# A change to a kernel

A Trainium2 kernel in Tile. Each change is traced through the code before it is run; then its result is given, and at the end why.

## The inputs

From the reference program:

~~~python
D_MODEL = 2048
BATCH = 1
SEQ = 256
DEPTH = 2
CHUNK = 64
EPS = 1e-6
HG_HEADS = 8
HG_DK = 128
HG_DV = 128
HG_WIDTH = HG_HEADS * HG_DV
HG_COLS = (HG_HEADS * HG_DK, HG_HEADS * HG_DK, HG_WIDTH, HG_WIDTH)
RW_HEADS = 16
RW_N = 64
RW_WIDTH = RW_HEADS * RW_N
RW_DECAY_LORA = 64
RW_AAA_LORA = 64
RW_GATE_LORA = 160
RW_GN_EPS = 64e-5
RW_COLS = (RW_WIDTH, RW_WIDTH, RW_WIDTH, RW_DECAY_LORA, RW_AAA_LORA, RW_GATE_LORA)
ML_HEADS = 4
ML_DQK = 128
ML_DV = 256
ML_GATE_CAP = 15.0
ML_COLS = (ML_HEADS * ML_DQK, ML_HEADS * ML_DQK, ML_HEADS * ML_DV, ML_HEADS, ML_HEADS, ML_HEADS * ML_DV)
MB_HEADS = 16
MB_HEADDIM = 64
MB_D_INNER = MB_HEADS * MB_HEADDIM
MB_D_STATE = 128
MB_GROUPS = 2
MB_CONV = 4
MB_XBC = MB_D_INNER + 2 * MB_GROUPS * MB_D_STATE
MB_COLS = (MB_D_INNER, MB_XBC, MB_HEADS)
E_IN_EVEN = sum(HG_COLS) + sum(RW_COLS)
E_IN_ODD = sum(ML_COLS) + sum(MB_COLS)
MIX_WIDTH_EVEN = HG_WIDTH + RW_WIDTH
MIX_WIDTH_ODD = ML_HEADS * ML_DV + MB_D_INNER
~~~

The reference program's inputs, by name, type and shape:

~~~text
x: float32 [1, 256, 2048]
norm_mix: float32 [2, 2048]
norm_ffn: float32 [2, 2048]
norm_final: float32 [2048]
w_in_even: float32 [1, 2048, 7456]
w_out_even: float32 [1, 2048, 2048]
hg_lb_table: float32 [2, 1024]
hg_norm: float32 [1, 1024]
rw_mu: float32 [1, 3360]
rw_w0: float32 [1, 1024]
rw_w2: float32 [1, 64, 1024]
rw_a0: float32 [1, 1024]
rw_a2: float32 [1, 64, 1024]
rw_g2: float32 [1, 160, 1024]
rw_k_k: float32 [1, 1024]
rw_k_a: float32 [1, 1024]
rw_r_k: float32 [1, 16, 64]
rw_ln_w: float32 [1, 1024]
rw_ln_b: float32 [1, 1024]
w_in_odd: float32 [1, 2048, 5656]
w_out_odd: float32 [1, 2048, 2048]
ml_i_bias: float32 [1, 4]
ml_f_bias: float32 [1, 4]
ml_norm: float32 [1, 1024]
mb_conv_w: float32 [1, 4, 1536]
mb_conv_b: float32 [1, 1536]
mb_dt_bias: float32 [1, 16]
mb_A_log: float32 [1, 16]
mb_D: float32 [1, 16]
mb_norm: float32 [1, 1024]
ffn_w_up: float32 [2, 2048, 11264]
ffn_w_down: float32 [2, 5632, 2048]
~~~

## The kernel

This version passes the check below. Parts that the changes do not touch are left out, as marked.

~~~python
import math
from contextlib import ExitStack
import numpy as np
import concourse.bacc as bacc
import concourse.bass as bass
import concourse.tile as tile
from concourse import bass_utils, mybir
from concourse.masks import make_identity
from concourse._compat import with_exitstack
F32 = mybir.dt.float32
F32R = mybir.dt.float32r
U32 = mybir.dt.uint32
# ... lines 13 to 15 left out
PSUM = bass.MemoryType.PSUM
P = 128
S = 256
D = 2048
KT = D // P
DFF = 5632
WK = 2
FWK = 2
# ... lines 24 to 30 stand in the diff
               b=10, B=11, bt=11, K=12, kt=12, Bg=13, X32=13, Y32=13.5, Kg=14, y=14)
QUAD_COL = dict(inv=0, gap=8, sm=16, var=24, z=32, tmp=96, sh=160, rhs0=544, rhs1=672, st1=800, st2=928, st3=1056,
# ... lines 33 to 38 stand in the diff
HG_F = 1024
HG_I = 2048
HG_G = 3072
RW0 = 4096
RW_L = RW0 + 3072
# ... lines 44 to 49 left out
class Arena:
    def __init__(self, *tiles):
        self.tiles, self.used = list(tiles), 0
        self.tile = self.tiles.pop(0)
    def take(self, shape):
        n = math.prod(shape[1:])
        if self.used + n > self.tile.shape[1]:
            self.tile, self.used = self.tiles.pop(0), 0
        v = self.tile[0:shape[0], self.used:self.used + n]
# ... lines 59 to 64 stand in the diff
        self.n = 0
        ep = lambda *x, **k: ctx.enter_context(tc.tile_pool(*x, **k))
        self.const = Arena(self.t(ep(name="const", bufs=1), [P, 1344], "const"))
        self.act_pool = ep(name="act", bufs=10)
        self.wp = ep(name="wts", bufs=2)
        self.small = self.stage = ep(name="small", bufs=2)
# ... lines 71 to 77 stand in the diff
        return pool.tile(shape, dt, tag=tag, name=f"{tag}_{self.n}", **kw)
    def bank(self):
        return self.t(self.pm, [P, 512], "m")
    def mul(self, out, a, b):
        self.nc.vector.tensor_tensor(out=out, in0=a, in1=b, op=ALU.mult)
# ... lines 83 to 86 left out
    def stt(self, out, a, s, b, op0, op1):
        self.nc.vector.scalar_tensor_tensor(out=out, in0=a, scalar=s, in1=b, op0=op0, op1=op1)
    def ts(self, out, a, s1, op0, s2=None, op1=None):
        if op1 is None:
            self.nc.vector.tensor_scalar(out=out, in0=a, scalar1=s1, scalar2=None, op0=op0)
        else:
            self.nc.vector.tensor_scalar(out=out, in0=a, scalar1=s1, scalar2=s2, op0=op0, op1=op1)
    def act(self, out, a, f, **k):
        self.nc.scalar.activation(out=out, in_=a, func=f, **k)
# ... lines 96 to 99 left out
    def mm(self, out, lhsT, rhs, start=True, stop=True):
        self.nc.tensor.matmul(out, lhsT, rhs, start=start, stop=stop)
# ... lines 102 to 123 left out
    def even_masks(self, c):
# ... lines 125 to 131 left out
        for tl, m, n in ((self.bd, 64, 64), (self.b8, 8, 8), (self.e8, 8, 1), (self.e32, 32, 1)):
# ... lines 133 to 135 left out
        for m in (1, 2, 4, 8, 16, 32, 64):
            tl = self.t(c, [P, P], f"lev{m}")
# ... lines 138 to 142 left out
    def even_masks_2(self, c):
        nc = self.nc
        up = self.t(c, [P, P], "up2")
        def fold(tag, x, n, o=None):
            o = self.t(c, [P, n], tag) if o is None else o
            nc.vector.tensor_reduce(out=o, in_=x.rearrange("p (j n) -> p n j", n=n), axis=AX.X, op=ALU.add)
            return o
        self.upsi = self.t(c, [P, 2, 64], "upsi")
        self.up4 = self.t(c, [P, 4, 64], "up4")
        self.mul(up, self.up, self.bd)
        fold("upi", up, 64, self.upsi[:, 1])
        self.sub(up, up, self.ident)
        fold("ups", up, 64, self.upsi[:, 0])
        self.mul(up, up, self.b8)
        fold("up8", up, 64, self.up4[:, 0])
        for i, m in enumerate((8, 16, 32)):
            fold("lev", self.lev[m], 64, self.up4[:, i + 1])
        self.id8 = fold("id8", self.ident, 8)
        self.m8, self.m32 = fold("m8", self.e8, 4), fold("m32", self.e32, 2)
    def same_block(self, v, size, keep, first=0):
        nb, n = v.shape[1:]
        pat = lambda x: [[x, nb], [0, n]]
        self.nc.gpsimd.affine_select(out=v, in_=v, compare_op=ALU.is_ge, fill=0.0, base=-first,
# ... lines 166 to 172 stand in the diff
        col = self.t(self.const, [P, P], "col" + tag)
# ... lines 174 to 180 stand in the diff
        ps = self.bank()
        self.tr(ps[:, 0:P], stage)
        nc.vector.tensor_copy(out=col, in_=ps[:, 0:P])
        cols = {n: col[:, o:o + rows] for (n, _, rows, _), o in zip(parts, off.values())}
        cols["all_" + tag] = col
        return cols
    def load_columns(self):
        a = self.a
        f = lambda ap: ap.rearrange("(r c) -> r c", c=P)
        self.c = {}
        self.c.update(self.columns("a", [
            ("norm_mix", a["norm_mix"].rearrange("l (r c) -> (l r) c", c=P), 32, P),
            ("norm_ffn", a["norm_ffn"].rearrange("l (r c) -> (l r) c", c=P), 32, P),
            ("hg_norm", f(a["hg_norm"][0]), 8, P),
            ("hg_lb", a["hg_lb_table"].rearrange("l (r c) -> (l r) c", c=P), 16, P),
# ... lines 196 to 202 stand in the diff
        self.c.update(self.columns("b", [
            ("mu", f(a["rw_mu"][0, 0:3328]), 26, P),
            ("mut", a["rw_mu"][0:1, 3328:3360], 1, 32),
            ("w0", f(a["rw_w0"][0]), 8, P),
            ("a0", f(a["rw_a0"][0]), 8, P),
            ("k_k", f(a["rw_k_k"][0]), 8, P),
            ("k_a", f(a["rw_k_a"][0]), 8, P),
# ... lines 210 to 220 stand in the diff
    def weight_tiles(self):
        return [self.t(self.wp, [P, WK, 512], tag, F32 if tag == "raw" else F32R, bufs=n) for tag, n in RING.items()]
    def weights(self, src):
        n, c = src.shape[1:]
        raw, hi, lo = (t[:, :, 0:n * c] for t in self.weight_tiles())
        for i in range(n):
            self.nc.sync.dma_start(raw[:, :, i * c:(i + 1) * c], src[:, i, :].rearrange("(k p) c -> p k c", p=P))
        self.split(hi, lo, raw)
        return hi, lo
    def weights_ahead(self, src, n, pool):
        raw = self.t(pool, [P, n * WK, 512], "raw", bufs=FRAW)
        self.nc.sync.dma_start(raw, src.rearrange("(k p) c -> p k c", p=P))
        for i in range(n):
# ... lines 234 to 244 stand in the diff
                if g % (FWK * WK) == 0:
                    parts = self.weights_ahead(w[r:r + FWK * WK * P, c0:c0 + 512], FWK, pool)
                hi, lo = next(parts)
            for j in range(WK):
                xh, xl = xt(ks[g + j])
                first, last = g + j == 0, g + j == nk - 1
                for t in range(2):
                    sl = slice(t * P, (t + 1) * P)
                    self.mm(ps[t], xh[:, sl], hi[:, j, :], start=first, stop=False)
                    self.mm(ps[t], xh[:, sl], lo[:, j, :], start=False, stop=False)
                    self.mm(ps[t], xl[:, sl], hi[:, j, :], start=False, stop=last)
                    yield
        return ps
    def bulk_b(self, xt, w):
        ncol = w.shape[1] * w.shape[2]
        nb = (ncol + P - 1) // P
        ps = [self.t(self.ps, [P, 2, S], "b") for _ in range((nb + 1) // 2)]
        for g in range(0, KT, WK):
            hi, lo = self.weights(w[g * P:(g + WK) * P])
            for j in range(WK):
                xh, xl = xt(g + j)
                first, last = g + j == 0, g + j == KT - 1
                for b in range(nb):
                    n = min(P, ncol - b * P)
                    o = ps[b // 2][0:n, b % 2, :]
                    cs = slice(b * P, b * P + n)
                    self.mm(o, hi[:, j, cs], xh, start=first and b % 2 == 0, stop=False)
                    self.mm(o, hi[:, j, cs], xl, start=False, stop=False)
                    self.mm(o, lo[:, j, cs], xh, start=False, stop=last and (b % 2 == 1 or b == nb - 1))
                    if b % 2 == 1 or b == nb - 1:
                        yield
        return ps
    def flow(self, bulk, lanes, ratio):
        self.queue = {k: [] for k in lanes}
        self.active = {k: [] for k in lanes}
        self.left = {}
        rest = {}
        credit = 0.0
        while bulk is not None or self.busy():
            for k, n in lanes.items():
                q, act = self.queue[k], self.active[k]
                while q and len(act) < n:
                    act.append(q.pop(0))
                for g in list(act):
                    if rest.get(id(g)):
                        rest[id(g)] -= 1
                        continue
                    got = next(g, self)
                    if got is self:
                        act.remove(g)
                        rest.pop(id(g), None)
                    elif got:
                        rest[id(g)] = got
            credit += ratio
            while bulk is not None and (credit >= 1.0 or not self.busy()):
                credit = max(credit - 1.0, 0.0)
                if next(bulk, self) is self:
                    bulk = None
    def busy(self):
        return any(self.queue.values()) or any(self.active.values())
    def put(self, kind, group, task):
        self.left[group] = self.left.get(group, 0) + 1
        def counted():
            yield from task
            self.left[group] -= 1
        self.queue[kind].append(counted())
    def wait(self, *groups):
        while any(self.left.get(g) for g in groups):
            yield
    def run_all(self, g):
        while True:
            try:
                next(g)
            except StopIteration as e:
                return e.value
    def slot(self, dt=F32):
        return self.t(self.act_pool, [P, 8, S], "act", dt)
    def halves(self):
        return self.slot(F32R), self.slot(F32R)
    def at(self, halves):
        return lambda k: tuple(x[:, k % 8, :] for x in halves[k // 8])
# ... lines 326 to 330 left out
    def norm_stats(self, tag):
        nc = self.nc
        ss = self.t(self.small, [P, 2, 4], "ss")
        for cb in range(4):
            for t in range(2):
                junk = self.t(self.stage, [P, 512], "xs")
                self.act(junk, self.h[t][:, cb * 512:(cb + 1) * 512], AF.Square, accum_out=ss[:, t, cb:cb + 1])
        r = self.t(self.small, [P, 2], "rs")
# ... lines 339 to 356 stand in the diff
                gb = g[:, cb * 4:cb * 4 + 4].unsqueeze(2).broadcast_to([P, 4, P])
                self.mul(xs, ps.rearrange("p (j t) -> p j t", t=P), gb)
# ... lines 359 to 365 stand in the diff
            dg = self.t(self.small, [P, P], "diag")
            self.ts(dg, self.ident, rstd[:, t:t + 1], ALU.mult)
            self.mm(ps[:, t * P:(t + 1) * P], self.ones, dg)
        bc = self.t(self.small, [P, S], "rstdbc", bufs=1)
        self.nc.scalar.copy(out=bc, in_=ps[:, 0:S])
        return bc
# ... lines 372 to 378 stand in the diff
            both = self.slot(F32R)
            hi, lo = both[:, 0:4], both[:, 4:8]
# ... lines 381 to 387 stand in the diff
    def ffn(self, l):
        up, dn = self.a["ffn_w_up"][l], self.a["ffn_w_down"][l]
        xt, rstd = self.normed_t(self.c["norm_ffn"][:, l * 16:(l + 1) * 16])
        with self.tc.tile_pool(name=f"ffn{l}", bufs=2) as fp:
            for blocks in ((0, 1, 2, 3), (4, 5, 6, 7), (8, 9, 10)):
                halves = [self.halves() for _ in range((len(blocks) + 1) // 2)]
                for i, b in enumerate(blocks):
                    pg = self.run_all(self.bulk_a(xt, up, b * 512, list(range(KT)), pool=fp))
                    sg = self.t(fp, [P, 2, 512], "sg")
                    for t in range(2):
                        self.act(sg[:, t, :], pg[t], AF.Silu, scale=rstd[:, t:t + 1])
                    pu = self.run_all(self.bulk_a(xt, up, DFF + b * 512, list(range(KT)), pool=fp))
                    for t in range(2):
# ... lines 401 to 407 left out
                        sl = (slice(None), slice(o, o + 4), slice(t * P, (t + 1) * P))
                        self.split(*(v[sl] for v in halves[i // 2]), pv)
                gt = self.at(halves)
                ks = list(range(4 * len(blocks)))
                for cb in range(4):
                    ps = self.run_all(self.bulk_a(gt, dn, cb * 512, ks, rows0=blocks[0] * 512, pool=fp))
                    for t in range(2):
                        hs = self.h[t][:, cb * 512:(cb + 1) * 512]
                        self.add(hs, hs, ps[t])
    def lerp(self, out, ps, r, n=P):
# ... lines 418 to 446 stand in the diff
            q, j = divmod(p, 2)
            if j == 0:
                yield from self.wait(f"rw{q - AHEAD}")
# ... lines 450 to 503 stand in the diff
            self.nc.tensor.matmul(out[s], lhsT[s], rhs[s], start=start, stop=stop)
    def T(self, tag, shape=(P, S), bufs=2):
        return self.t(self.mx, list(shape), tag, bufs=bufs)
    def quad_tile(self, tag, shape):
        at = int(QUAD_AT[tag] * 512) if tag in QUAD_AT else QUAD + QUAD_COL[tag]
        v = self.lane[0:shape[0], at:at + math.prod(shape[1:])]
        names = "abcd"[:len(shape) - 1]
        return v.rearrange(f"p ({' '.join(names)}) -> p {' '.join(names)}", **dict(zip(names, shape[1:])))
    def rwkv_quad(self, q, r, k, v):
        nc, c = self.nc, self.c
        CM, W = (P, 8, 64), (P, 2 * S)
        T = lambda tag, shape=W: self.quad_tile(tag, shape)
        ps2 = slice(q * 2, q * 2 + 2)
        flat = lambda x: x.rearrange("p c n -> p (c n)")
        sg, aa, gate = (flat(x[:, ps2, :]) for x in (self.sg, self.aa, self.gate))
        V8 = lambda x: x.rearrange("p (c t) -> p c t", t=64)
        pairs = lambda x: x.rearrange("p (j c) t -> p j c t", j=2)
        halves = lambda x: ((q * 2 + j, x[:, j * S:(j + 1) * S]) for j in range(2))
        col = lambda n, p: c[n][:, p:p + 1]
        C4, C8 = range(4), range(8)
        by = lambda x, n: x.unsqueeze(1).broadcast_to([P, n] + list(x.shape[1:]))
        bank8 = lambda: self.bank().rearrange("p (c t) -> p c t", t=64)
        rows = [slice(h * 64, (h + 1) * 64) for h in range(2)]
        def heads(out, lhsT, rhs, cs=C8):
            for ch in cs:
                self.both(out[:, ch, :], lhsT[:, ch, :], rhs[:, ch, :])
        def turned(x, cs=C8):
            ps = bank8()
            for ch in cs:
                for s in rows:
                    self.mm(ps[s, ch, :], x[s, ch, :], self.ident[s, s])
# ... lines 535 to 541 stand in the diff
        self.stt(k2, k2, 1.0, k, ALU.add, ALU.mult)
        for p, x in halves(bon):
            js = slice((p - q * 2) * S, (p - q * 2 + 1) * S)
            self.stt(x, r[:, js], col("r_k", p), k2[:, js], ALU.mult, ALU.mult)
        yield 1
        ps = self.bank()
        for t in C4:
            self.mm(ps[:, t * 2:t * 2 + 2], sq[:, t * P:(t + 1) * P], self.bd[:, 0:P:64])
        inv = T("inv", (P, 8))
        self.ts(inv, ps[:, 0:8], 1e-24, ALU.max)
# ... lines 552 to 559 left out
        self.act(V8(E), R8, AF.Exp, scale=KAPPA)
# ... lines 561 to 566 left out
        self.act(AR, AR, AF.Exp, scale=-KAPPA)
        self.act(gap, gap, AF.Exp, scale=-KAPPA)
        ps = self.bank()
# ... lines 570 to 577 left out
        ps = self.bank()
# ... lines 579 to 584 left out
        nc.scalar.copy(out=vt, in_=turned(V8(v)))
# ... lines 586 to 599 left out
        for j in range(2):
            js = slice(j * 4, j * 4 + 4)
# ... lines 602 to 606 left out
        for j in range(2):
            js = slice(j * 4, j * 4 + 4)
# ... lines 609 to 623 left out
        for n in range(1, 7):
            w = 7 - n
            self.mul(tmp[:, :, 0:w], sh[:, n - 1, :, n + 1:8], z[:, :, n:n + 1].broadcast_to([P, 8, w]))
# ... lines 627 to 630 left out
        for n, o in (("Bg", bt), ("Kg", kt)):
            nc.scalar.copy(out=part(o), in_=part(turned(turns[n], C3)))
        yield
        X, Y, Y64 = T("X32", (P, 8, 32)), T("Y32", (P, 8, 32)), T("Y", (P, 8, 2, 32))
# ... lines 635 to 642 stand in the diff
        for i, m in enumerate((8, 16, 32)):
            yield
            ps = self.bank()[:, 0:S].rearrange("p (c n) -> p c n", n=32)
            heads(ps, M4[:, i + 1], X)
            y = T("y", (P, 8, 32))
            nc.scalar.copy(out=y, in_=ps)
            yield
            ps = self.bank()[:, 0:S].rearrange("p (c n) -> p c n", n=32)
# ... lines 651 to 661 left out
        def chunk(x, ch):
            return pairs(x)[:, :, ch, :]
        def summed(ch, *terms):
            ps = self.bank()[:, 0:P].rearrange("p (j t) -> p j t", j=2)
            for i, (lhsT, rhs) in enumerate(terms):
                for j in range(2):
                    self.both(ps[:, j, :], lhsT[:, j * 4 + ch, :], rhs(j), start=i == 0 and j == 0,
                              stop=i == len(terms) - 1 and j == 1)
            return ps
        own = lambda x, ch: lambda j: x[:, j * 4 + ch, :]
        state = lambda ch: lambda j: st[ch][:, j, :]
# ... lines 673 to 684 stand in the diff
                st[ch + 1] = T(f"st{ch + 1}", (P, 2, 64))
                if ch:
                    sd = T("sd", (P, 2, 64))
                    self.mul(sd, st[ch], gap[:, :, ch:ch + 1].broadcast_to([P, 2, 64]))
                    self.add(st[ch + 1], sd, pst)
# ... lines 690 to 692 left out
        po = bank8()
        for i in C8:
            j, ch = divmod(i, 4)
# ... lines 696 to 702 left out
        self.sub(o, po, sm.unsqueeze(2).broadcast_to(list(CM)))
# ... lines 704 to 708 left out
        yield 1
        self.mul(o, o, var.unsqueeze(2).broadcast_to(list(CM)))
        yield 1
        oc = T("oc")
# ... lines 713 to 719 stand in the diff
        nc, c, mx, T = self.nc, self.c, self.mx, self.T
        lt = c["hg_lb"]
        mxx, e0, e1, lb, oml = (self.t(self.wk, [P, 8], f"lb{i}") for i in range(5))
        nc.vector.tensor_tensor(out=mxx, in0=lt[:, 0:8], in1=lt[:, 8:16], op=ALU.max)
        self.sub(e0, lt[:, 0:8], mxx)
        self.sub(e1, lt[:, 8:16], mxx)
        self.act(e0, e0, AF.Exp)
        self.act(e1, e1, AF.Exp)
        self.add(e1, e0, e1)
# ... lines 729 to 739 stand in the diff
        vs = self.slot().rearrange("p (i t h) s -> p i t (h s)", i=2, t=2)
        self.vv, sg = vs[:, 0], vs[:, 1]
# ... lines 742 to 760 stand in the diff
        k = f
        L, en = (self.T("he", (P, 2, S), 3) for _ in range(2))
        self.act(L, f, AF.Abs)
        self.act(L, L, AF.Exp, scale=-1.0)
# ... lines 765 to 778 stand in the diff
        T = lambda tag, shape=W, bufs=1: self.T(tag, shape, bufs)
        flat = lambda x: x.rearrange("p h s -> p (h s)")
# ... lines 781 to 793 stand in the diff
            mid = V(b)[:, :, m - 1:m].broadcast_to([P, 2 * S // (2 * m), m])
            self.sub(V(e)[:, :, 0:m], mid, V(b)[:, :, 0:m])
            self.sub(V(e)[:, :, m:2 * m], V(b)[:, :, m:2 * m], mid)
            self.act(e, e, AF.Exp)
# ... lines 798 to 803 left out
        ps = self.bank()[:, 0:16].rearrange("p (a n) -> p a n", n=4)
# ... lines 805 to 808 left out
        for m in (1, 2, 4, 8, 16, 32, 64):
            nh = P // (2 * m)
            ps = self.bank()[:, 0:S].rearrange("p (a j r) -> p a j r", a=4, r=m)
            ef = flat(e)
            for a in range(4):
                half = ef.rearrange("p (j r) -> p j r", r=2 * m)[:, a * nh:(a + 1) * nh, m:2 * m]
                self.mm(ps[:, a], ef[:, a * P:(a + 1) * P], half)
            mask = self.lev[m].bitcast(U32).rearrange("p (j r) -> p j r", r=2 * m)[:, :, m:2 * m]
            nc.vector.copy_predicated(out=own.rearrange("p a (j r) -> p a j r", r=2 * m)[:, :, :, m:2 * m],
# ... lines 818 to 823 stand in the diff
                self.sub(e[:, :, lo], b[:, :, P - 1:P].broadcast_to([P, 2, P]), b[:, :, lo])
                self.act(e[:, :, hi], b[:, :, hi], AF.Exp)
                self.act(e[:, :, lo], e[:, :, lo], AF.Exp)
                self.mul(e[:, :, hi], e[:, :, hi], q[:, :, hi])
                self.mul(e[:, :, lo], e[:, :, lo], k[:, :, lo])
            yield
        ps = self.bank()[:, 0:S].rearrange("p (h t) -> p h t", t=P)
        for h in range(2):
            self.mm(ps[:, h, :], e[:, h, 0:P], e[:, h, P:S])
        cross = T("hcr", (P, 2, P))
        nc.scalar.copy(out=cross, in_=ps)
        yield
        po = self.bank().rearrange("p (h t s) -> p h t s", h=2, t=2)
# ... lines 837 to 842 left out
        sq, on = (T("he", (P, 2, 2, P), 3) for _ in range(2))
# ... lines 844 to 851 left out
        ps = self.bank().rearrange("p (h t s) -> p h t s", h=2, t=2)
# ... lines 853 to 856 left out
    def gate_consts(self):
        nc, a, c = self.nc, self.a, self.const
        self.gb = self.t(c, [80, 1], "gb")
        nc.gpsimd.memset(self.gb, 0.0)
        self.alog = self.t(c, [80, 1], "alog")
        nc.gpsimd.memset(self.alog, 0.0)
        col = lambda x: x.rearrange("o c -> c o")
        nc.sync.dma_start(self.gb[0:4], col(a["ml_i_bias"]))
        nc.sync.dma_start(self.gb[32:36], col(a["ml_f_bias"]))
        nc.sync.dma_start(self.gb[64:80], col(a["mb_dt_bias"]))
        nc.sync.dma_start(self.alog[64:80], col(a["mb_A_log"]))
        self.dcol = self.t(c, [P, 16], "dcol")
        nc.sync.dma_start(self.dcol, a["mb_D"].broadcast_to([P, 16]))
# ... lines 870 to 872 left out
        raw, hi, lo = (t.rearrange("p k c -> p (k c)")[:, 0:640].rearrange("p (k c) -> p k c", c=80)
                       for t in self.weight_tiles())
# ... lines 875 to 880 left out
    def gates(self, xt, bc, wk, rowp, cols):
        nc = self.nc
        ps = self.t(self.ps, [P, 2, S], "b")
# ... lines 884 to 893 left out
        T = lambda tag, rows=80: self.t(wk, [rows, S], tag)
# ... lines 895 to 908 left out
        self.act(e, e, AF.Exp, scale=-1.0)
# ... lines 910 to 927 left out
        lf, m, F = T("lf", 4), T("m", 4), T("F", 4)
# ... lines 929 to 945 left out
        ar = rowp[64:80]
# ... lines 947 to 952 left out
        ps = self.bank()
# ... lines 954 to 956 left out
        self.rows = [self.t(self.mx, [P, S], f"row{i}", F32R, bufs=1) for i in range(2)]
        self.split(*self.rows, rowp)
        self.pick = self.t(self.mx, [P, P], "pick", F32R, bufs=1)
        nc.scalar.copy(out=self.pick, in_=self.ident)
        self.cols = cols
    def odd_layer(self):
        c = self.c
        w = self.a["w_in_odd"][0]
        xt, rstd = self.normed_t(c["norm_mix"][:, 16:32])
        bc = self.rstd_rows(rstd)
        with self.tc.tile_pool(name="mix1", bufs=2) as mx:
            self.mx = mx
            wk = self.wk = Arena(self.t(mx, [P, 3608], "kept", bufs=1))
# ... lines 970 to 972 left out
    def odd_bulk(self, xt, w, rstd, bc, rowp, cols):
        nc, c, mx = self.nc, self.c, self.mx
        wide = lambda x: x.rearrange("p (t a) s -> p t (a s)", t=2)
        sz = wide(self.slot())
        scratch = Arena(*(self.slot().rearrange("p k s -> p (k s)") for _ in range(3)))
        xbc = self.t(self.wk, [P, 4, S], "xbc")
        def gate(cb):
# ... lines 980 to 985 left out
        x, ml = wide(self.slot()), wide(self.slot())
        qk = self.slot()
        for g in (2, 0, 1):
            ps = yield from self.bulk_b(xt, w[:, MB_X + g * 512:MB_X + (g + 1) * 512].unsqueeze(1))
            xs = xbc if g == 2 else self.t(mx, [P, 4, S], "xs")
            for b in range(2):
                cv = self.t(mx, [P, 2, S], "cv")
                self.scaled(cv, ps[b], bc)
                for j in range(2):
# ... lines 995 to 998 left out
                    for n in range(1, 4):
                        self.stt(y[:, n:S], cv[:, j, 0:S - n], wc(3 - n), y[:, n:S], ALU.mult, ALU.add)
                    self.act(xs[:, b * 2 + j, :], y, AF.Silu, bias=c["conv_b"][:, i:i + 1])
            if g < 2:
                for t in range(2):
                    ps = self.bank()
                    for j in range(4):
                        self.tr(ps[:, j * P:(j + 1) * P], xs[:, j, t * P:(t + 1) * P])
                    nc.scalar.copy(out=x[:, t, g * 512:(g + 1) * 512], in_=ps)
                self.put("m", "mb", self.mamba(x, xbc, sz, g))
        yield from self.mlstm(xt, w, rstd, bc, ml, qk)
# ... lines 1010 to 1019 stand in the diff
        ps = self.bank()
        self.mm(ps[:, 0:S], bm[:, 0:P], cm)
        self.mm(ps[:, S:S + P], bm[:, P:S], cm[:, P:S])
        cb = self.t(mx, [P, 3, P], "cb")
        self.mul(cb[:, 0, :], ps[:, 0:P], self.up)
        nc.scalar.copy(out=cb[:, 1, :], in_=ps[:, P:S])
        self.mul(cb[:, 2, :], ps[:, S:S + P], self.up)
        yield
        py = [self.bank().rearrange("p (h c) -> p h c", c=64) for _ in range(2)]
        for i in range(8):
# ... lines 1030 to 1034 left out
            hs = slice(h * 64, (h + 1) * 64)
# ... lines 1036 to 1055 left out
        for j in range(4):
# ... lines 1057 to 1060 left out
            self.act(sz[:, :, k * P:(k + 1) * P], ps.rearrange("p (t s) -> p t s", s=P), AF.Identity,
                     scale=c["mb_norm"][:, k:k + 1])
    def pair_decays(self, row):
        ps = self.bank()[:, 0:S]
# ... lines 1065 to 1067 left out
        col = lambda t: self.cols[:, t, row:row + 1]
# ... lines 1069 to 1073 left out
        nc, c, mx, cols = self.nc, self.c, self.mx, self.cols
        q, k = qk[:, 0:4, :], qk[:, 4:8, :]
        for o, c0 in ((q, 0), (k, 512)):
# ... lines 1077 to 1085 left out
        for cb in range(2):
# ... lines 1087 to 1097 left out
    def mlstm_head(self, h, q, k, v, og, em):
        nc, c, mx, cols = self.nc, self.c, self.mx, self.cols
# ... lines 1100 to 1102 left out
        ps = self.bank()
# ... lines 1104 to 1107 left out
        po = [self.bank()[:, 0:257] for _ in range(2)]
# ... lines 1109 to 1125 left out
        on = self.t(mx, [P, 2, 256], "mlon")
        for t in range(2):
            self.stt(on[:, t, :], po[t][:, 0:256], ss[:, t:t + 1], og[:, t, h * 256:(h + 1) * 256],
                     ALU.mult, ALU.mult)
        yield
        for j in range(2):
            ps = self.bank()[:, 0:S]
            for t in range(2):
                self.tr(ps[:, t * P:(t + 1) * P], on[:, t, j * P:(j + 1) * P])
            kb = h * 2 + j
            self.act(og[:, :, kb * P:(kb + 1) * P], ps.rearrange("p (t s) -> p t s", s=P), AF.Identity,
                     scale=c["ml_norm"][:, kb:kb + 1])
# ... lines 1138 to 1145 stand in the diff
        self.ffn(0)
        self.odd_layer()
        with self.tc.tile_pool(name="fin", bufs=1) as fp:
            gb = self.t(fp, [P, D], "gb")
            self.nc.sync.dma_start(gb, self.a["norm_final"].unsqueeze(0).broadcast_to([P, D]))
            self.ffn(1)
            self.final(gb)
    def final(self, gb):
        nc = self.nc
        rstd = self.norm_stats("f")
        ov = self.out.rearrange("(t p) d -> p t d", p=P)
        cs = [slice(i * 512, (i + 1) * 512) for i in range(4)]
# ... lines 1158 to 1184 left out
~~~

## The check

Each version is built for the chip and then run in the instruction-level simulator with its race detector on. The run must end, and the outputs must be finite and agree with the reference within bounds. A version can fail by a data race, a semaphore race, a deadlock, NaN or inf, wrong values, a read of memory that it has not written, or a refusal by the build. The simulator fills memory that was never written with NaN and refuses most reads of bytes that still belong to an earlier tile. Tile gives a tile its slot at its first write; tiles of one tag take their slots in the order in which the code first writes them, while other ready work may be reordered; a deadlock over slots is found when the kernel is built.

## Change 1, to the kernel above

~~~diff
--- before.py
+++ after.py
@@ -24,7 +24,7 @@
 FRAW = 3
 RING = dict(raw=3, whi=3, wlo=3)
 AHEAD = 2
-ORDER = 'hpphhpphpphpph'
+ORDER = 'hlpphpphhpphpph'
 EVEN_RATIO = 3.0
 ODD_RATIO = 3.0
 QUAD_AT = dict(bon=0, AR=1, kka=3, mrb=3, vt=4, E=5, mak=5, o=5, invw=6, sq=6, kk=7, M4=7, Y=7, oc=7, sqk=8, u=8, k2=9,
@@ -33,6 +33,7 @@
                 sd=1184)
 QUAD = 15 * 512
 LANE = QUAD + 1312
+LORA = 3 * 1024 + 6 * 256
 EPS = 1e-6
 RW_GN_EPS = 64e-5
 KAPPA = math.exp(-0.5)
@@ -59,6 +60,14 @@
         self.used += n
         names = "abcd"[:len(shape) - 1]
         return v.rearrange(f"p ({' '.join(names)}) -> p {' '.join(names)}", **dict(zip(names, shape[1:])))
+class Ring:
+    def __init__(self, tile, n, size):
+        self.views = [tile[:, i * size:(i + 1) * size] for i in range(n)]
+    def take(self, shape):
+        v = self.views.pop(0)
+        self.views.append(v)
+        names = "abcd"[:len(shape) - 1]
+        return v.rearrange(f"p ({' '.join(names)}) -> p {' '.join(names)}", **dict(zip(names, shape[1:])))
 class Trunk:
     def __init__(self, ctx, tc, a, out):
         self.ctx, self.tc, self.nc, self.a, self.out = ctx, tc, tc.nc, a, out
@@ -71,7 +80,7 @@
         self.ps = ep(name="psb", bufs=4, space=PSUM)
         self.pm = ep(name="psm", bufs=4, space=PSUM)
     def t(self, pool, shape, tag, dt=F32, bufs=None):
-        if isinstance(pool, Arena):
+        if isinstance(pool, (Arena, Ring)):
             return pool.take(shape)
         self.n += 1
         kw = {} if bufs is None else {"bufs": bufs}
@@ -166,7 +175,7 @@
                                      pattern=pat(-size), channel_multiplier=1)
         self.nc.gpsimd.affine_select(out=v, in_=v, compare_op=ALU.is_ge, fill=0.0, base=first + keep - 1,
                                      pattern=pat(size), channel_multiplier=-1)
-    def columns(self, tag, parts):
+    def columns(self, tag, parts, queue):
         nc = self.nc
         stage = self.t(self.small, [P, P], "diag")
         nc.gpsimd.memset(stage, 0.0)
@@ -174,7 +183,7 @@
         r = 0
         off = {}
         for name, ap, rows, width in parts:
-            nc.sync.dma_start(stage[r:r + rows, 0:width], ap)
+            queue.dma_start(stage[r:r + rows, 0:width], ap)
             off[name] = r
             r += rows
         assert r <= P
@@ -196,7 +205,7 @@
             ("ml_norm", f(a["ml_norm"][0]), 8, P),
             ("mb_norm", f(a["mb_norm"][0]), 8, P),
             ("conv_b", f(a["mb_conv_b"][0]), 12, P),
-        ]))
+        ], self.nc.scalar))
     def load_more_columns(self):
         a = self.a
         f = lambda ap: ap.rearrange("(r c) -> r c", c=P)
@@ -210,11 +219,11 @@
             ("r_k", a["rw_r_k"][0].rearrange("(r h) c -> r (h c)", h=2), 8, P),
             ("ln_w", f(a["rw_ln_w"][0]), 8, P),
             ("ln_b", f(a["rw_ln_b"][0]), 8, P),
-        ]))
+        ], self.nc.sync))
         self.c["mu"] = self.c["all_b"][:, 0:27]
         self.c.update(self.columns("c", [
             ("conv_w", a["mb_conv_w"][0].rearrange("j (r c) -> (j r) c", c=P), 48, P),
-        ]))
+        ], self.nc.sync))
     def split(self, hi, lo, src):
         self.nc.scalar.copy(out=hi, in_=src)
         self.sub(lo, src, hi)
@@ -234,11 +243,11 @@
             hi, lo = (self.t(self.wp, [P, WK, 512], tag, F32R, bufs=RING[tag]) for tag in ("whi", "wlo"))
             self.split(hi, lo, raw[:, i * WK:(i + 1) * WK, :])
             yield hi, lo
-    def bulk_a(self, xt, w, c0, ks, rows0=0, pool=None):
+    def bulk_a(self, xt, w, c0, ks, rows0=0, pool=None, rows=None):
         ps = [self.t(self.ps, [P, 512], "b") for _ in range(2)]
         nk = len(ks)
         for g in range(0, nk, WK):
-            r = rows0 + g * P
+            r = rows0 + g * P if rows is None else rows[g]
             if pool is None:
                 hi, lo = self.weights(w[r:r + WK * P, c0:c0 + 512].unsqueeze(1))
             else:
@@ -339,18 +348,13 @@
         nc.vector.tensor_reduce(out=r, in_=ss, axis=AX.X, op=ALU.add)
         self.rsqrt(r, 1.0 / D, EPS)
         return r
-    def normed_t(self, g, scaled=False):
+    def normed_t(self, g):
         halves = [self.halves() for _ in range(2)]
-        rstd = self.norm_stats("n") if scaled else None
         for cb in range(4):
             xh, xl = halves[cb // 2]
             for t in range(2):
                 ps = self.bank()
                 src = self.h[t][:, cb * 512:(cb + 1) * 512]
-                if scaled:
-                    hs = self.t(self.stage, [P, 512], "xs")
-                    self.act(hs, src, AF.Identity, scale=rstd[:, t:t + 1])
-                    src = hs
                 for j in range(4):
                     self.tr(ps[:, j * P:(j + 1) * P], src[:, j * P:(j + 1) * P])
                 xs = self.t(self.stage, [P, 4, P], "xs")
@@ -359,7 +363,7 @@
                 o = cb % 2 * 4
                 sl = (slice(None), slice(o, o + 4), slice(t * P, (t + 1) * P))
                 self.split(xh[sl], xl[sl], xs)
-        return self.at(halves), rstd if scaled else self.norm_stats("n")
+        return self.at(halves), self.norm_stats("n")
     def rstd_rows(self, rstd):
         ps = self.bank()
         for t in range(2):
@@ -372,7 +376,8 @@
     def scaled(self, out, ps, bc):
         nb = out.shape[1]
         self.mul(out, ps[:, 0:nb, :], bc.unsqueeze(1).broadcast_to([P, nb, S]))
-    def out_proj(self, w, mix, rows0, n=8):
+    def out_proj(self, w, mix, rows):
+        n = len(rows)
         if n == 8:
             hi, lo = self.halves()
         else:
@@ -381,7 +386,7 @@
         for k in range(0, n, 2):
             self.split(*(x[:, k:k + 2, :].rearrange("p k (t s) -> p k t s", s=P) for x in (hi, lo)), mix(k))
         for cb in range(4):
-            ps = yield from self.bulk_a(lambda k: (hi[:, k, :], lo[:, k, :]), w, cb * 512, list(range(n)), rows0=rows0)
+            ps = yield from self.bulk_a(lambda k: (hi[:, k, :], lo[:, k, :]), w, cb * 512, list(range(n)), rows=rows)
             for t in range(2):
                 hs = self.h[t][:, cb * 512:(cb + 1) * 512]
                 self.add(hs, hs, ps[t])
@@ -418,29 +423,29 @@
         self.act(out, ps, AF.Identity, scale=self.omu[0:n, r:r + 1])
         self.stt(out[:, 1:S], ps[:, 0:S - 1], self.c["mu"][0:n, r:r + 1], out[:, 1:S], ALU.mult, ALU.add)
     def even_layer(self):
-        nc, a, c = self.nc, self.a, self.c
-        w = a["w_in_even"][0]
+        c = self.c
+        w = self.a["w_in_even"][0]
         with ExitStack() as es:
             pool = lambda name, n: es.enter_context(self.tc.tile_pool(name=name, bufs=n))
             masks = pool("masks", 1)
-            with self.tc.tile_pool(name="start", bufs=6) as self.stage:
-                xt, _ = self.normed_t(c["norm_mix"][:, 0:16], scaled=True)
+            mx = self.mx = pool("mix0", 1)
+            self.lane = self.t(mx, [P, LANE], "lane")
+            self.wk = Arena(self.t(mx, [P, 600], "masks2"))
+            self.stage = Ring(self.lane[:, LORA:], 6, 512)
+            xt, self.rstd = self.normed_t(c["norm_mix"][:, 0:16])
             self.stage = self.small
-            self.load_more_columns()
-            self.gate_consts()
+            self.bc = self.rstd_rows(self.rstd)
             self.masks()
             self.even_masks(Arena(self.t(masks, [P, 1684], "masks")))
-            self.omu = self.t(self.const, [P, 27], "omu")
-            self.ts(self.omu, c["mu"], -1.0, ALU.mult, 1.0, ALU.add)
-            self.sg, self.aa, self.gate = (self.slot() for _ in range(3))
-            with self.tc.tile_pool(name="lora", bufs=1) as lp:
-                self.lora(xt, w, *(self.slot().rearrange("p k s -> p (k s)") for _ in range(2)),
-                          self.t(lp, [P, 3, S], "lora"))
-            mx = self.mx = pool("mix0", 1)
-            wk = self.wk = Arena(self.t(mx, [P, 600], "masks2"))
-            self.even_masks_2(wk)
-            self.lane = self.t(mx, [P, LANE], "lane")
-            self.flow(self.even_bulk(xt, w), dict(rw=1, hg=1), EVEN_RATIO)
+            self.flow(self.even_bulk(xt, w), dict(rw=1, hg=1, lo=1), EVEN_RATIO)
+    def even_consts(self):
+        self.load_more_columns()
+        self.gate_consts()
+        self.even_masks_2(self.wk)
+        self.omu = self.t(self.const, [P, 27], "omu")
+        self.ts(self.omu, self.c["mu"], -1.0, ALU.mult, 1.0, ALU.add)
+        self.half_rstd = self.t(self.small, [P, 2], "halfrs", bufs=1)
+        self.ts(self.half_rstd, self.rstd, 0.5, ALU.mult)
     def even_bulk(self, xt, w):
         wr = w[:, RW0:RW_L].rearrange("d (i c) -> d i c", i=3)
         def pair(p):
@@ -450,54 +455,72 @@
                 self.rkv = self.T("rkv", (P, 3, 2, S), AHEAD)
             rkv = self.rkv
             ps = yield from self.bulk_b(xt, wr[:, :, p * P:(p + 1) * P])
+            u = self.T("rkvs", (P, 3, S), 1)
+            for i in range(2):
+                self.scaled(u[:, i * 2:min(i * 2 + 2, 3), :], ps[i], self.bc)
             for i in range(3):
-                self.lerp(rkv[:, i, j, :], ps[i // 2][:, i % 2, :], i * 8 + p)
+                self.lerp(rkv[:, i, j, :], u[:, i, :], i * 8 + p)
             if j == 1:
+                yield from self.wait("lo")
                 self.put("rw", f"rw{q}", self.rwkv_quad(q, *(rkv[:, i].rearrange("p j s -> p (j s)") for i in range(3))))
         hg = self.hgrn(xt, w)
         pairs = iter(range(8))
         for x in ORDER:
             if x == "p":
                 yield from pair(next(pairs))
+            elif x == "l":
+                yield from self.lora(xt, w)
             else:
                 yield from next(hg)
         self.load_x()
         wo = self.a["w_out_even"][0]
         half = lambda v: v.rearrange("p t (j s) -> p j t s", s=P)
-        def rw(i):
-            yield from self.wait(f"rw{i * 2}", f"rw{i * 2 + 1}")
-            yield from self.out_proj(wo, lambda k: self.gate[:, i * 4 + k:i * 4 + k + 2, :].rearrange(
-                "p k (t s) -> p k t s", s=P), 1024 + i * 512, 4)
-        yield from rw(0)
-        for i in range(2):
-            yield from self.wait(f"hg{i * 2}", f"hg{i * 2 + 1}")
-            yield from self.out_proj(wo, lambda k: half(self.hgo[i])[:, k:k + 2], i * 512, 4)
-        yield from rw(1)
-    def lora(self, xt, w, s0, s1, s2):
+        hgo = lambda k: half(self.hgo[k // 4])[:, k % 4:k % 4 + 2]
+        rwo = lambda k: self.gate[:, k:k + 2, :].rearrange("p k (t s) -> p k t s", s=P)
+        yield from self.wait("rw0", "rw1", "hg0", "hg1")
+        yield from self.out_proj(wo, lambda k: rwo(k) if k < 4 else hgo(k - 4),
+                                 [1024 + k * P for k in range(4)] + [k * P for k in range(4)])
+        yield from self.wait("hg2", "hg3")
+        yield from self.out_proj(wo, lambda k: hgo(k + 4), [512 + k * P for k in range(4)])
+        yield from self.wait("rw2", "rw3")
+        yield from self.out_proj(wo, lambda k: rwo(k + 4), [1536 + k * P for k in range(4)])
+    def lora(self, xt, w):
         nc, a, c = self.nc, self.a, self.c
-        wa, g2 = s0[:, 0:1024], s0[:, 1024:2048]
-        g2t, tl, gl, gt = s1[0:32, 0:1024], s2[:, 0, :], s2[:, 1, :], s2[0:32, 2, :]
+        self.sg, self.aa, self.gate = (self.slot() for _ in range(3))
+        ar = Arena(self.lane)
+        wa, g2, g2t = (self.t(ar, [P, 1024], x) for x in ("wa", "g2", "g2t"))
+        tl, gl, gt = (self.t(ar, [P, S], x) for x in ("tl", "gl", "gt"))
+        u = self.t(ar, [P, 2, S], "u"), self.t(ar, [P, 1, S], "u2")
+        assert ar.used == LORA
+        g2t, gt = g2t[0:32], gt[0:32]
         nc.sync.dma_start(wa[0:64], a["rw_w2"][0])
         nc.sync.dma_start(wa[64:128], a["rw_a2"][0])
         nc.sync.dma_start(g2, a["rw_g2"][0, 0:128])
         nc.sync.dma_start(g2t, a["rw_g2"][0, 128:160])
-        ps = self.run_all(self.bulk_b(xt, w[:, RW_L:RW_L + 288].unsqueeze(1)))
-        self.lerp(tl, ps[0][:, 0, :], 24)
+        ps = yield from self.bulk_b(xt, w[:, RW_L:RW_L + 288].unsqueeze(1))
+        self.scaled(u[0], ps[0], self.bc)
+        self.mul(u[1][0:32, 0, :], ps[1][0:32, 0, :], self.bc[0:32])
+        self.lerp(tl, u[0][:, 0, :], 24)
         self.act(tl[0:64], tl[0:64], AF.Tanh)
-        self.lerp(gl, ps[0][:, 1, :], 25)
+        self.lerp(gl, u[0][:, 1, :], 25)
         self.act(gl, gl, AF.Sigmoid)
-        self.lerp(gt, ps[1][0:32, 0, :], 26, n=32)
+        self.lerp(gt, u[1][0:32, 0, :], 26, n=32)
         self.act(gt, gt, AF.Sigmoid)
-        for p in range(8):
-            pw, pa, pg = (self.bank()[:, 0:S] for _ in range(3))
-            cs = slice(p * P, (p + 1) * P)
-            self.mm(pw, wa[0:64, cs], tl[0:64])
-            self.mm(pa, wa[64:128, cs], tl[64:128])
-            self.act(self.sg[:, p, :], pw, AF.Sigmoid, bias=c["w0"][:, p:p + 1])
-            self.act(self.aa[:, p, :], pa, AF.Sigmoid, bias=c["a0"][:, p:p + 1])
-            self.mm(pg, g2[:, cs], gl, stop=False)
-            self.mm(pg, g2t[:, cs], gt, start=False)
-            nc.scalar.copy(out=self.gate[:, p, :], in_=pg)
+        def gates():
+            for p in range(8):
+                yield
+                ps = self.bank()
+                pw, pg = ps[:, 0:S], ps[:, S:2 * S]
+                pa = self.bank()[:, 0:S]
+                cs = slice(p * P, (p + 1) * P)
+                self.mm(pw, wa[0:64, cs], tl[0:64])
+                self.mm(pa, wa[64:128, cs], tl[64:128])
+                self.mm(pg, g2[:, cs], gl, stop=False)
+                self.mm(pg, g2t[:, cs], gt, start=False)
+                self.act(self.sg[:, p, :], pw, AF.Sigmoid, bias=c["w0"][:, p:p + 1])
+                self.act(self.aa[:, p, :], pa, AF.Sigmoid, bias=c["a0"][:, p:p + 1])
+                nc.scalar.copy(out=self.gate[:, p, :], in_=pg)
+        self.put("lo", "lo", gates())
     def both(self, out, lhsT, rhs, start=True, stop=True):
         for h in range(2):
             s = slice(h * 64, (h + 1) * 64)
@@ -535,7 +558,7 @@
             return ps
         kk, sq, k2, bon = T("kk"), T("sqk"), T("k2"), T("bon")
         for p, x in halves(kk):
-            self.ts(x, k[:, (p - q * 2) * S:(p - q * 2 + 1) * S], col("k_k", p), ALU.mult)
+            self.act(x, k[:, (p - q * 2) * S:(p - q * 2 + 1) * S], AF.Copy, scale=col("k_k", p))
         self.act(sq, kk, AF.Square)
         for p, x in halves(k2):
             self.ts(x, self.aa[:, p, :], -1.0, ALU.add, col("k_a", p), ALU.mult)
@@ -635,8 +658,8 @@
         self.mul(Y.rearrange("p c (j n) -> p c j n", n=8), z.unsqueeze(2).broadcast_to([P, 8, 4, 8]),
                  self.m8.unsqueeze(1).unsqueeze(3).broadcast_to([P, 8, 4, 8]))
         def widened():
-            self.mul(Y64, Y.unsqueeze(2).broadcast_to([P, 8, 2, 32]),
-                     self.m32.unsqueeze(1).unsqueeze(3).broadcast_to([P, 8, 2, 32]))
+            for j in range(2):
+                self.act(Y64[:, :, j, :], Y, AF.Copy, scale=self.m32[:, j:j + 1])
         nc.vector.transpose(out=flat(X), in_=flat(Y))
         widened()
         Yf = Y64.rearrange("p c j n -> p c (j n)")
@@ -673,12 +696,12 @@
         for ch in C4:
             pr = summed(ch, (mak, own(vt, ch)), *([(A8, state(ch))] if ch else []))
             rhs = T(f"rhs{ch % 2}", (P, 2, 64))
-            nc.vector.tensor_copy(out=rhs, in_=pr)
+            nc.scalar.copy(out=rhs, in_=pr)
             yield
             pu = self.bank()[:, 0:P].rearrange("p (j t) -> p j t", j=2)
             for j in range(2):
                 self.both(pu[:, j, :], Yf[:, j * 4 + ch, :], rhs[:, j, :])
-            nc.vector.tensor_copy(out=chunk(u, ch), in_=pu)
+            nc.scalar.copy(out=chunk(u, ch), in_=pu)
             if ch < 3:
                 yield
                 pst = summed(ch, (kt, own(vt, ch)), (bt, own(u, ch)))
@@ -713,7 +736,7 @@
         po = flat(turned(o))
         for p, x in halves(oc):
             js = slice((p - q * 2) * S, (p - q * 2 + 1) * S)
-            self.ts(x, po[:, js], col("ln_w", p), ALU.mult, col("ln_b", p), ALU.add)
+            self.act(x, po[:, js], AF.Identity, scale=col("ln_w", p), bias=col("ln_b", p))
         self.add(oc, oc, bon)
         self.mul(gate, oc, gate)
     def hgrn(self, xt, w):
@@ -729,11 +752,12 @@
         nc.vector.reciprocal(out=e1, in_=e1)
         self.mul(e0, e0, e1)
         self.sub(lb, e0, e0)
-        self.ts(oml, lb, -1.0, ALU.mult, 1.0, ALU.add)
+        self.ts(oml, lb, -0.5, ALU.mult, 0.5, ALU.add)
         self.hgo = []
-        self.hkeys = self.slot()
         for half in range(2):
             yield self.hgrn_values(xt, w, half)
+            if not half:
+                self.hkeys = self.slot()
             for g in (half * 2, half * 2 + 1):
                 yield self.hgrn_keys(xt, w, g, lb, oml)
     def hgrn_values(self, xt, w, half):
@@ -742,19 +766,22 @@
         self.hgo.append(sg)
         ps = yield from self.bulk_a(xt, w, HG_I + half * 512, list(range(KT)))
         for t in range(2):
-            self.nc.scalar.copy(out=self.vv[:, t, :], in_=ps[t])
+            self.act(self.vv[:, t, :], ps[t], AF.Identity, scale=self.rstd[:, t:t + 1])
+        if not half:
+            self.even_consts()
         ps = yield from self.bulk_a(xt, w, HG_G + half * 512, list(range(KT)))
         for t in range(2):
-            self.act(sg[:, t, :], ps[t], AF.Tanh, scale=0.5)
+            self.act(sg[:, t, :], ps[t], AF.Tanh, scale=self.half_rstd[:, t:t + 1])
             self.ts(sg[:, t, :], sg[:, t, :], 0.5, ALU.mult, 0.5, ALU.add)
     def hgrn_keys(self, xt, w, g, lb, oml):
         T = self.T
         yield from self.wait(f"hg{g - 2}")
         ps = yield from self.bulk_b(xt, w[:, 0:2048].rearrange("d (i c) -> d i c", i=2)[:, :, g * S:(g + 1) * S])
         q, f = (self.hkeys[:, i:i + 2, :] for i in (g % 2 * 4, g % 2 * 4 + 2))
-        self.act(q, ps[0], AF.Tanh, scale=0.5)
-        self.stt(q, q, 1.0, ps[0], ALU.add, ALU.mult)
-        self.nc.scalar.copy(out=f, in_=ps[1])
+        self.scaled(q, ps[0], self.bc)
+        self.act(f, q, AF.Tanh, scale=0.5)
+        self.stt(q, f, 1.0, q, ALU.add, ALU.mult)
+        self.scaled(f, ps[1], self.bc)
         sl = slice(g % 2 * S, (g % 2 + 1) * S)
         self.put("hg", f"hg{g}", self.hgrn_heads(g * 2, q, f, self.vv[:, :, sl], self.hgo[g // 2][:, :, sl], lb, oml))
     def hgrn_gates(self, f, lf, lb, oml, hd):
@@ -765,14 +792,16 @@
         self.ts(en, f, -80.0, ALU.max)
         self.act(en, en, AF.Exp, scale=-1.0)
         self.act(L, L, AF.Ln, bias=1.0)
+        yield
         for j in range(2):
             self.act(en[:, j, :], en[:, j, :], AF.Ln, scale=lb[:, hd + j:hd + j + 1], bias=1.0)
         self.stt(lf, f, 0.0, L, ALU.min, ALU.subtract)
         self.stt(k, f, 0.0, L, ALU.max, ALU.add)
+        yield
         self.act(k, k, AF.Exp, scale=-1.0)
         self.add(lf, lf, en)
         for j in range(2):
-            self.ts(k[:, j, :], k[:, j, :], oml[:, hd + j:hd + j + 1], ALU.mult, 0.5, ALU.mult)
+            self.act(k[:, j, :], k[:, j, :], AF.Copy, scale=oml[:, hd + j:hd + j + 1])
     def hgrn_heads(self, hd, q, k, vv, sg, lb, oml):
         nc, c = self.nc, self.c
         W = (P, 2, S)
@@ -781,13 +810,14 @@
         quarters = lambda x: x.rearrange("p (a t) -> p a t", t=P)
         heads = lambda x: x.rearrange("p t (h s) -> p h t s", s=P)
         lf = T("hlf")
-        self.hgrn_gates(k, lf, lb, oml, hd)
+        yield from self.hgrn_gates(k, lf, lb, oml, hd)
         yield
         b = T("hb")
         nc.vector.tensor_tensor_scan(out=flat(b), data0=self.rst2.rearrange("p c t -> p (c t)"), data1=flat(lf),
                                      initial=0.0, op0=ALU.mult, op1=ALU.add)
         qk = T("he", bufs=3)
         self.mul(qk, q, k)
+        yield
         def decayed(m):
             V = lambda x: flat(x).rearrange("p (j r) -> p j r", r=2 * m)
             e = T("he", bufs=3)
@@ -818,6 +848,8 @@
                                       mask=mask.unsqueeze(1).broadcast_to([P, 4, nh, m]), data=ps)
             if m < 64:
                 e = decayed(2 * m)
+                if m in (4, 16):
+                    yield
             else:
                 e = T("he", bufs=3)
                 lo, hi = slice(0, P), slice(P, S)
@@ -1010,10 +1042,10 @@
         wo = self.a["w_out_odd"][0]
         blocks = lambda mix: lambda k: mix.rearrange("p t (j s) -> p j t s", s=P)[:, k:k + 2]
         yield from self.wait("mb")
-        yield from self.out_proj(wo, blocks(sz), 1024)
+        yield from self.out_proj(wo, blocks(sz), [1024 + k * P for k in range(8)])
         for i in range(2):
             yield from self.wait(f"ml{i}")
-            yield from self.out_proj(wo, blocks(ml[:, :, i * 512:(i + 1) * 512]), i * 512, 4)
+            yield from self.out_proj(wo, blocks(ml[:, :, i * 512:(i + 1) * 512]), [i * 512 + k * P for k in range(4)])
     def mamba(self, x, xbc, sz, g):
         nc, c, mx, cols = self.nc, self.c, self.mx, self.cols
         bm, cm = xbc[:, g, :], xbc[:, 2 + g, :]
@@ -1138,8 +1170,8 @@
     def start(self):
         nc, a = self.nc, self.a
         self.constants()
+        self.load_columns()
         self.load_x()
-        self.load_columns()
     def run(self):
         self.start()
         self.even_layer()
~~~

### Trace

1. Hunks in order.
 - ORDER gains one "l", and its third "h" moves behind the next two "p". LORA = 3072 + 1536 = 4608. Class Ring is added, and t() accepts it.
 - columns() takes a queue: set a on scalar, sets b and c on sync.
 - bulk_a takes a rows list. normed_t loses its scaled branch. out_proj takes rows.
 - even_layer opens mix0 before normed_t, stages in lane[4608:], computes self.bc, and adds a lane "lo".
 - pair() adds "rkvs" (P,3,S) in mix0. The output projections are regrouped 8/4/4. lora becomes a bulk generator plus a gates task working in lane.
 - rwkv_quad moves several vector ops to scalar. hgrn halves oml, moves hkeys and rescales its inputs. hgrn_gates becomes a generator. odd out_proj gets row lists. start() loads columns before x.

2. Does ORDER match its generators? 'hlpphpphhpphpph' holds 6 h, 1 l and 8 p. hgrn yields values, keys0, keys1, values, keys2, keys3, which is 6. The pairs number 8, giving quads rw0 to rw3. Nothing runs dry.

3. Ring. `Ring(self.lane[:, LORA:], 6, 512)` uses columns 4608 to 7680, and LANE is 7680+1312 = 8992. Each view holds 512 words. take([P,512]) and take([P,4,P]) both need 512. A seventh take returns view 0 while an earlier split may still be reading it. All views belong to one tile, and Tile tracks accesses to it, so WAR waits order the rewrite. self.stage returns to small before rstd_rows.

4. Arena for lora: 3·1024 + 3·256 + 512 + 256 = 4608 = LORA, so the assert holds. Who overwrites these bytes? The rw quads use lane[0:...]. pair(1) does `yield from self.wait("lo")` before putting rw0, so all 8 gate steps are traced first and the quad's writes become tracked WARs. The stage bytes start at 4608, clear of wa and the rest.

5. Can that wait spin for ever at trace time? put("lo", "lo", ...) sets left to 1, and flow has `lo=1`. Each round advances the lanes before spending bulk credit, so left reaches 0 after about nine rounds. It closes there.

6. Missing normalisation. xt is now x·gain without rstd. Each consumer in turn:
 - vv: Identity with scale rstd[:, t], rows being tokens.
 - Output gate: Tanh with half_rstd = 0.5·rstd.
 - Keys: q = ps0·bc, f = tanh(0.5q), q = (f+1)q, then f = ps1·bc. f is overwritten only after q has read it.
 - rkv: i=0 fills u[:,0:2]; i=1 fills u[:,2:3] from ps[1][:,0:1].
 - lora: 288 columns give blocks of 128, 128 and 32; the last is multiplied on partitions 0:32 with bc[0:32].
 All are covered, and scaling before the token shift is the right order, since lerp mixes neighbouring tokens. Each VectorE op takes only one PSUM tensor.

7. Names before use. The first h runs even_consts after the HG_I bulk and before the HG_G gate, so half_rstd exists for its first read. omu and mu exist before l and p. m8, m32 and id8 exist before rw0. hg_lb comes from set a, in start(). rstd has tag "rs" with two buffers and bc has one, and the next norm_stats comes in the ffn. rstd_rows reads self.ones and runs before self.masks(). The place where ones is made is left out, so that order cannot be checked from the print.

8. Arena masks2: lb takes 5·8 = 40; even_masks_2 takes 128+128+256+8+4+2 = 526. The sum is 566, within 600, whichever comes first.

9. Act slots, 10. If h holds two: h 2, xt 4, vs0, sg, aa, gate make 10. hkeys and vs1 then take the slots of h, whose readers ended with norm_stats. The reload of h waits for two xt slots, freed by the last bulk matmuls, which depend on no later slot. The n=8 projection takes the other two. The following n=4 needs one, released by the first projection's matmuls or by hkeys after hg3. No cycle appears. hkeys is created at the second h, after the lora slots, and is first written there, while sg, aa and gate are first written in gates() p=0. Could gates() come after hkeys' first write? pair(1) waits on lo before the second h, so the order is sg/aa/gate, then hkeys.

10. PSUM in gates(): pw is columns 0:256 and pg 256:512 of one bank. pw completes, then pg's first matmul starts a group and clears the bank's bits, not its data, as the Trainium skill's PSUM page says. The second pg matmul adds on bits that the first set. No other open group shares the bank. pa contracts partitions 64:128 from another row tile but has its own bank; pw, pg and the K=32 tail all include row group 0, so none are disjoint row tiles in one bank. Reads by scalar are ordered by bank tracking. No bank is held over a yield, so the third lane adds no hold on the four pm banks.

11. Projection rows. bulk_a reads 256 rows from rows[g], g = 0, 2, 4, 6: 1024, 1280, 0, 256. The mix at k=0, 2 is gate[0:4] (heads of rw0 and rw1), at k=4, 6 hgo[0]. Then 512 and 768 go with hgo[1], 1536 and 1792 with gate[4:8]. The waits rw0, rw1, hg0, hg1, then hg2, hg3, then rw2, rw3 cover them. The odd lists equal the old rows0 + g·128.

12. Moved ops. Copy with a [P,1] scale on kk, Y64 and k: the ScalarE page allows pointer scale operands. Y64[:, :, j, :] and Y are both (P,8,32), and m32[:, j:j+1] is [P,1]. oc uses Identity with scale and bias read from one PSUM bank into SBUF. The k factor was oml·0.5; oml is now 0.5−0.5·lb, the same value, and has no other printed reader. The u and rhs copies from PSUM are legal on scalar.

13. hgrn_gates is called with `yield from`, so its body runs. Its yields split only the single hg lane, so the "he" rotation keeps its order. The yield at m=4, 16 comes after copy_predicated has consumed ps.

14. Space. mix0 gains 3 KiB for rkvs and small gains a tiny halfrs, while the start and lora pools vanish. The total cannot be formed from the printed lines.

15. start(): set a is transposed before h is loaded; its ident comes with constants() as before. The staging memset precedes the scalar-queue DMAs by tracked dependency.

16. No fault was met. The riskiest new access is the lora data in lane under the quads, closed by `yield from self.wait("lo")` with Tile's tracking. Residual doubt lies in the unprinted origin of self.ones and in the 3 KiB of growth. A pass is the forecast.

Verdict before the run: it passes the check (chance of passing: 84 in 100).

### Result

The version passed the check. It also gave the right result on a Trainium2 chip.

## Why change 1 passed

A near version failed with a data race:

~~~text
PsumBankConflict: PSUM bank conflict (core 0): PE WRITE(m_120_835) and the earlier PE WRITE(m_120_835) both use PSUM bank 4, partitions 0-31, and nothing orders them: the earlier instruction is PE instruction #402 and engine PE is only synchronized with PE instructions through #390. PSUM collision: two Tensor Engine matmuls from different row tiles (stationary operands at SBUF partitions 0 and 64, tiling mode 64x128) write the same PSUM bank quadrant (partitions 0-127 and 0-127) without ordering. The PE array runs different row tiles of one tiling mode concurrently; on trn2 this is NRT error 1004 (PSUM_COLLISION) at 4 or more fp32 columns per matmul and silently wrong sums at 1-2 columns.
[cut]
~~~

From that version to this one:

~~~diff
--- before.py
+++ after.py
@@ -510,13 +510,14 @@
             for p in range(8):
                 yield
-                pwa = self.bank().rearrange("p (i s) -> p i s", i=2)
-                pg = self.bank()[:, 0:S]
+                ps = self.bank()
+                pw, pg = ps[:, 0:S], ps[:, S:2 * S]
+                pa = self.bank()[:, 0:S]
                 cs = slice(p * P, (p + 1) * P)
-                self.mm(pwa[:, 0, :], wa[0:64, cs], tl[0:64])
-                self.mm(pwa[:, 1, :], wa[64:128, cs], tl[64:128])
+                self.mm(pw, wa[0:64, cs], tl[0:64])
+                self.mm(pa, wa[64:128, cs], tl[64:128])
                 self.mm(pg, g2[:, cs], gl, stop=False)
                 self.mm(pg, g2t[:, cs], gt, start=False)
-                self.act(self.sg[:, p, :], pwa[:, 0, :], AF.Sigmoid, bias=c["w0"][:, p:p + 1])
-                self.act(self.aa[:, p, :], pwa[:, 1, :], AF.Sigmoid, bias=c["a0"][:, p:p + 1])
+                self.act(self.sg[:, p, :], pw, AF.Sigmoid, bias=c["w0"][:, p:p + 1])
+                self.act(self.aa[:, p, :], pa, AF.Sigmoid, bias=c["a0"][:, p:p + 1])
                 nc.scalar.copy(out=self.gate[:, p, :], in_=pg)
         self.put("lo", "lo", gates())
~~~

The easiest place to break is `gates()`. `self.mm(pw, wa[0:64, cs], tl[0:64])` and `self.mm(pa, wa[64:128, cs], tl[64:128])` use row tiles starting at partitions 0 and 64. The deciding rule is in the message and in the Trainium skill's PSUM page: two TensorE writes from different row tiles of one tiling mode must not meet unordered in one bank and quadrant. Queue order does not give that ordering.

The version keeps them apart with `pa = self.bank()[:, 0:S]`. The near version wrote both into `pwa`, and the message names one tile, m_120_835, bank 4, and stationary operands at partitions 0 and 64. It does not print the two source lines; the `pwa` pair is the likely one, being the only pair in the differing lines with those start partitions.

Sharing `ps` between `pw` and `pg` is sound. `g2[:, cs]` spans all 128 rows and `g2t[:, cs]` starts at partition 0, so both include the rows where `wa[0:64, cs]` starts. The `pw` sum is finished before `pg` opens its group, and clearing bits leaves its data. The kernel before the change was protected by `pw, pa, pg = (self.bank()[:, 0:S] for _ in range(3))`.

The trace in hindsight. The forecast was right. Step 10 decided it: it put `pa` in "its own bank" and found that `pw`, `pg` and the tail share row group 0. Step 16 ranked the `lane` reuse as the riskiest access, while the near run's failure lay in the banks that step 10 had closed. The doubts in steps 7 and 14, about where `self.ones` is made and whether the 3 KiB of `rkvs` fits, are settled by the build and the run. Step 9 rested on the unprinted lines that load `h`, as its "If h holds two" says.

To carry over. When matmul outputs are repacked to save PSUM banks, compare the start partitions of the stationary operands: outputs from row tiles at 0 and 64 of one tiling mode that would meet in one bank and quadrant need separate banks or quadrants, or an ordering stronger than the TensorE queue.
